# A change to a kernel

A Trainium2 kernel in raw Bass. Each change is traced through the code before it is run; then its result is given, and at the end why.

## The inputs

From the reference program:

~~~python
D_MODEL = 1024
BATCH = 1
SEQ = 512
DEPTH = 2
GRID_W = 64
CTX_LEN = 256
ATTN_HEADS = 4
ATTN_HEAD_DIM = 64
ATTN_V_DIM = 2 * ATTN_HEAD_DIM
ATTN_WIDTH = ATTN_HEADS * ATTN_V_DIM
QK_WIDTH = ATTN_HEADS * 2 * ATTN_HEAD_DIM
POOL_WINDOWS = (2, 4, 8, 16)
POOL_WIDTH = D_MODEL // 4
POOL_GROUP = POOL_WIDTH // len(POOL_WINDOWS)
CONV_WIDTH = D_MODEL // 4
CONV_KERNEL = 31
CONV_PAD = CONV_KERNEL // 2
MIX_WIDTH = ATTN_WIDTH + POOL_WIDTH + CONV_WIDTH
IN_WIDTH = 2 * QK_WIDTH + ATTN_WIDTH + POOL_WIDTH + 2 * CONV_WIDTH
SPLITS = (QK_WIDTH, 2 * QK_WIDTH, 2 * QK_WIDTH + ATTN_WIDTH,
          2 * QK_WIDTH + ATTN_WIDTH + POOL_WIDTH,
          2 * QK_WIDTH + ATTN_WIDTH + POOL_WIDTH + CONV_WIDTH)
FFN_HIDDEN = ((8 * D_MODEL + 3 * 256 - 1) // (3 * 256)) * 256
ROPE_THETA = 10000.0
EPS = 1e-6
BLOCK_Q = 128
DEPTH_2 = 1
V_HEAD_DIM = 128
QK_NOPE_DIM = 128
QK_ROPE_DIM = 64
Q_LORA_RANK = 256
KV_LORA_RANK = 256
MLA_HEADS = D_MODEL // (2 * V_HEAD_DIM)
def setup_inputs(seed=0):
    out = dict(first_inputs(seed))
    for name, value in second_inputs(seed + 1).items():
        if name != "x":
            out[name + "_2"] = value
    return out
def setup_inputs(seed=0):
    import zlib
    import numpy as np
    out = dict(_drawn_inputs(seed))
    spreads = {}
    factors = {'b_mod': 3.061,
     'norm1_g': 8.0,
     'q_norm_g': 8.0,
     'k_norm_g': 8.0,
     'lambda_q1': 6.71,
     'lambda_k1': 8.0,
     'lambda_q2': 27.064,
     'lambda_k2': 2.846,
     'subln_g': 46.277,
     'pool_scale': 8.0,
     'conv_dw_b': 64.0,
     'conv_ln_g': 64.0,
     'conv_ln_b': 64.0,
     'norm2_g': 6.446,
     'ctx_2': 6.376,
     'c_ctx_2': 2.701,
     'b_mod_2': 2.929,
     'g_norm_mix_2': 4.187,
     'g_norm_ffn_2': 16.298,
     'g_q_norm_2': 24.841,
     'w_uq_2': 3.503,
     'g_kv_norm_2': 24.499,
     'lb_fwd_2': 8.0,
     'lb_bwd_2': 8.0,
     'g_hgrn_norm_2': 44.445}
    for name, (base, spread) in spreads.items():
        noise = np.random.default_rng([zlib.crc32(name.encode()), seed]).standard_normal(out[name].shape)
        drawn = base * np.exp(spread * noise) if base else spread * noise
        out[name] = __import__('jax').numpy.asarray(drawn.astype(out[name].dtype))
    for name, factor in factors.items():
        out[name] = (out[name] * factor).astype(out[name].dtype)
    return out
~~~

## The kernel

This version passes the check below. Parts that the changes do not touch are left out, as marked.

~~~python
import math
from contextlib import ExitStack
import numpy as np
import concourse.bass as bass
from concourse import mybir
F32 = mybir.dt.float32
F32R = mybir.dt.float32r
I32 = mybir.dt.int32
ALU = mybir.AluOpType
ACT = mybir.ActivationFunctionType
AXX = mybir.AxisListType.X
P = 128
D = 1024
KD = D // P
# ... lines 15 to 32 left out
CHUNK = 64
# ... lines 34 to 36 left out
A_N1, A_N2, A_SUB, A_PS, A_DWB, A_LNG, A_LNB = 0, 16, 32, 34, 38, 42, 46
A_GM, A_GF, A_GQ, A_GKV, A_LBF, A_LBB, A_GHN, A_GFIN = 50, 58, 66, 68, 70, 78, 86, 87
A_C, A_CC, A_C2, A_CC2, A_ROWS = 95, 103, 111, 119, 127
B_DW, B_QG, B_KG = 0, 124, 126
C_ID, C_ONE, C_BLK, C_SWA, C_SWB, C_MF, C_MB, C_INVI, C_INVE, C_EPS, C_N = (
    0, 128, 256, 384, 512, 640, 768, 896, 898, 930, 932)
def constants():
# ... lines 44 to 53 left out
    for t in range(2):
        for half in range(2):
            w = WINDOWS[2 * t + half]
            rows = slice(64 * half, 64 * half + 64)
            c[rows, C_INVI + t] = np.float32(1.0 / w)
            left = [min(w, j + w - w // 2) for j in range(WPAD)]
            right = [min(w, WPAD - j + w // 2) for j in range(WPAD)]
            c[rows, C_INVE + 16 * t:C_INVE + 16 * t + 16] = (w / np.array(left + right)).astype(np.float32)
# ... lines 62 to 78 left out
def program(nc, a, out, layers=3):
# ... lines 80 to 102 left out
    mods_first = [(0, j) for j in range(8)]
# ... lines 104 to 114 left out
    mod_order = mods_first + [m for n, m in straight if n < base_ffn[0]]
# ... lines 116 to 118 left out
    mod_at = {m: i for i, m in enumerate(mod_order)}
    def mod_both(m):
        return m[0] == 0 or m[1] < 8
    mod_block = {m: n for n, m in straight}
    mod_ops = [0]
    for m in mod_order:
        mod_ops.append(mod_ops[-1] + (0 if m in mods_first else 2 * KD if mod_both(m) else KD))
    FFN_MODS = {0: 8, GROUPS[0]: 8 + GROUPS[0], HID // P - GROUPS[3]: MODN - GROUPS[3]}
    w_mod = [a["w_mod"][0], a["w_mod"][1], a["w_mod_2"][0]]
    b_mod = [a["b_mod"][0], a["b_mod"][1], a["b_mod_2"][0]]
# ... lines 129 to 150 left out
    with ctx:
        def sb(name, shape, dt=F32, scope=ctx):
            return scope.enter_context(nc.sbuf_tensor(name, shape, dt))
        def sem(name):
            return ctx.enter_context(nc.semaphore(name))
# ... lines 156 to 160 left out
        cond = sb("cond", [P, 2, KD, 2])
# ... lines 162 to 167 left out
        mod_bias = sb("mod_bias", [P, 2, 256])
# ... lines 169 to 177 left out
        mod_w = sb("mod_w", [P, 2, 2048])
# ... lines 179 to 197 left out
        with ExitStack() as s:
            l_square = sb("l_square", [P, 2, TOK], F32, s)
            l_root = sb("l_root", [P, 2, TOK], F32, s)
            l_tmp = sb("l_tmp", [P, TOK], F32, s)
        with ExitStack() as s:
            qk_sq = sb("qk_sq", [P, 2, TOK], F32, s)
            qk_g = sb("qk_g", [P, 2, LAT], F32, s)
            qk_cos = sb("qk_cos", [P, 2, LAT], F32, s)
            qk_wide = sb("qk_wide", [P, 2, TOK // P, 2, DH], F32, s)
            qk_sin = sb("qk_sin", [P, LAT], F32, s)
        with ExitStack() as s:
            y_out = sb("y_out", [P, LAT // P, D], F32, s)
        h_lo = sb("h_lo", [P, KD, TOK], F32R)
        with ExitStack() as s:
            vec_a = sb("vec_a", [P, P], F32, s)
# ... lines 213 to 218 stand in the diff
            xg = sb("xg", [P, 2, TOK], F32, s)
            hid_hi = sb("hid_hi", [P, GROUPS[0], TOK], F32R, s)
            hid_lo = sb("hid_lo", [P, GROUPS[0], TOK], F32R, s)
        with ExitStack() as s:
            qk = sb("qk", [P, 8, TOK], F32, s)
            v_nat = sb("v_nat", [P, TOK // P, 512], F32, s)
            u_pool = sb("u_pool", [P, 2, POOL_W], F32, s)
            u_conv = sb("u_conv", [P, 2, CONV_W], F32, s)
            with ExitStack() as s2:
                conv_acc = sb("conv_acc", [P, 2, CONV_W - 2 * PAD], F32, s2)
        with ExitStack() as s:
            cq = sb("cq", [P, 2, LAT], F32, s)
            ckv = sb("ckv", [P, 2, TOK], F32, s)
            kpe = sb("kpe", [P, TOK], F32, s)
            hq = sb("hq", [P, HEADS, LAT], F32, s)
# ... lines 234 to 236 left out
        mod_flat = mod_w[:, :, :].rearrange("p s n -> p (s n)")
# ... lines 238 to 240 left out
        ctx2_in = mod_w[:, 0, :].rearrange("p (t d) -> p t d", d=D)
        w_ukv = mod_w[:, 0, :].rearrange("p (k n) -> p k n", k=2)
        o_mla = mod_w[:, 1, :].rearrange("p (h t) -> p h t", h=HEADS)
        w_uq = f_back[:, 0:1536].rearrange("p (k n) -> p k n", k=2)
        mix_out = f_back[:, 1536:2560].rearrange("p (s t) -> p s t", s=2)
        v_l = v_h
        mix_sq = [cq[:, 0, :], cq[:, 1, :], ckv[:, 0, 0:LAT], ckv[:, 1, 0:LAT]]
        def g_part(at, size):
            return g_buf[:, at:at + size]
        g_sum, g_tail, g_l, g_n = (g_part(TOK * k, TOK) for k in range(4))
        g_q1, g_q2, g_k = (g_part(4 * TOK + LAT * k, LAT) for k in range(3))
        g_state = g_part(4 * TOK + 3 * LAT, 1024)
        g_decay, g_ref, g_last = (g_part(4 * TOK + 3 * LAT + 1024 + 16 * k, NCH) for k in range(3))
        g_mask = rot[:, 0, :]
        ffn_sg = xg
        ffn_h = sq
        ps = ctx.enter_context(nc.psum_tensor("ps", [P, 4096], F32))
        ident = const[:, C_ID:C_ID + P]
        ones = const[:, C_ONE:C_ONE + P]
        eps = const[:, C_EPS:C_EPS + 1]
        const_in, vec_in, x_in_done, rot_in = sem("const_in"), sem("vec_in"), sem("x_in_done"), sem("rot_in")
# ... lines 262 to 267 stand in the diff
        w_landed = [sem("w_landed0"), sem("w_landed1")]
        hi_ready, lo_ready, gemm_done = sem("hi_ready"), sem("lo_ready"), sem("gemm_done")
        psum_free = [sem("psum_free0"), sem("psum_free1")]
        n_sq, n_ss, n_std, n_xg, n_hi, n_h = (sem("n_sq"), sem("n_ss"), sem("n_std"), sem("n_xg"), sem("n_hi"),
                                              sem("n_h"))
        n_added, n_spread, n_turned = sem("n_added"), sem("n_spread"), sem("n_turned")
        conv_sg = sem("conv_sg")
        p_ctx = sem("p_ctx")
        p_sq, p_gain, p_ss, p_std, p_inv, p_spread, p_turned, p_swap, p_cos, p_sin, p_rot, p_done = (
            sem("p_sq"), sem("p_gain"), sem("p_ss"), sem("p_std"), sem("p_inv"), sem("p_spread"), sem("p_turned"),
            sem("p_swap"), sem("p_cos"), sem("p_sin"), sem("p_rot"), sem("p_done"))
        at_s, at_max, at_exp, at_a = sem("at_s"), sem("at_max"), sem("at_exp"), sem("at_a")
        at_t, at_copied, at_pv, at_saved = sem("at_t"), sem("at_copied"), sem("at_pv"), sem("at_saved")
        pad_ready, pool_ready = sem("pad_ready"), sem("pool_ready")
        m_sq, m_ss, m_std, m_o, m_hi, m_lo = (sem("m_sq"), sem("m_ss"), sem("m_std"), sem("m_o"), sem("m_hi"),
                                              sem("m_lo"))
# ... lines 284 to 313 left out
        def mod_part(ring, part, both):
            if part and both:
                return mod_ctx[:, ring, :]
            return mod_w[:, ring, 1024 * part:1024 * part + 256]
        MOD_AT = 1792
        def mod_save(copy, n):
            ms = mods_with.get(n, [])
            if ms:
                l, j = ms[0]
                at = 2048 * (n % 2) + MOD_AT
                copy(modc[:, l % 2, 2 * j:2 * (j + len(ms)), :],
                     ps[:, at:at + 4 * len(ms)].rearrange("p (e c) -> p e c", c=2)).then_inc(mod_saved, len(ms))
        def f_base(l, g0):
            return l * (HID // P) + g0
        ED = 2 * HEADS
        XT_STEPS = 12
        q_scale = 1.0 / math.sqrt(192)
# ... lines 331 to 362 stand in the diff
                        sp.wait_ge(gemm_done, base_in[before[0]])
                cols = slice(256 * j, 256 * j + 256)
                sp.dma_start(mod_w[:, i % 2, :].rearrange("p (k n) -> p k n", n=256),
                             w_mod[l][:, cols].rearrange("(k p) n -> p k n", p=P)).then_inc(mod_landed[i % 2], 16)
                sp.dma_start(mod_bias[0:1, i % 2, :], b_mod[l][cols].rearrange("(o n) -> o n", o=1)
                             ).then_inc(mod_landed[i % 2], 16)
            def load_in(l, b):
                n = base_in[l] + b
                s = n % 2
                if n >= 2:
                    sp.wait_ge(lo_ready, n - 1)
                w = in_width(l, b)
                to = raw[:, s, 0:KD * w].rearrange("p (k n) -> p k n", n=w)
                pieces = in_pieces(l, b)
                at = 0
                for first, width in pieces:
                    src = w_in[l][:, first:first + width].rearrange("(k p) n -> p k n", p=P)
                    if len(pieces) == 2:
                        sp.dma_start(to[:, :, at:at + width], src).then_inc(w_landed[s], 16)
                    else:
                        sp.dma_start(to[:, 0:4, :], src[:, 0:4, :]).then_inc(w_landed[s], 16)
                        sp.dma_start(to[:, 4:8, :], src[:, 4:8, :]).then_inc(w_landed[s], 16)
                    at += width
            def load_cols(n, s, weights, cols, k):
                sp.wait_ge(lo_ready, n - 1)
                to = raw[:, s, 0:k * 256].rearrange("p (k n) -> p k n", n=256)
# ... lines 389 to 401 stand in the diff
                    if b < n_in[l] and (l > 0 or b >= 2):
                        load_in(l, b)
                    for m in mods_with.get(base_in[l] + b - 1, []):
                        load_mod(m)
                if l < 2:
                    if l == 0:
                        sp.wait_ge(pad_ready, 1)
                    else:
                        sp.wait_ge(pw_ps, 2 * l)
                    for g in range(4):
                        half = 64 * (g % 2)
                        sp.dma_start(pool_wt[half:half + 64, g // 2, half:half + 64], a["pool_w"][l][g]).then_inc(pw_in, 16)
                for b in range(2):
                    load_cols(base_out[l] + b, b, w_out[l], slice(256 * b, 256 * b + 256), KD)
                if l == 1 and layers == 3:
                    sp.wait_ge(gemm_done, base_in[1] + 10)
                    sp.dma_start(ctx2_in, a["ctx_2"][0].rearrange("(t p) d -> p t d", p=P)).then_inc(ctx2_landed, 16)
                for m in mods_with.get(base_out[l], []):
                    load_mod(m)
# ... lines 421 to 431 left out
                for b in range(1, 4):
                    for m in mods_with.get(base_out[l] + b, []):
                        load_mod(m)
                if l == 1 and layers == 3:
                    sp.wait_ge(xt_done, XT_STEPS + 4)
                for b_up, b_down, g0, g in ffn_blocks(l):
                    with sp.Fori(0, g // 2) as i:
                        for s in range(2):
# ... lines 440 to 442 left out
                            for half, weights in ((0, w_gate[l]), (128, w_up[l])):
                                sp.dma_start(to[:, :, half:half + 128],
                                             weights[:, cols].rearrange("(k p) n -> p k n", p=P)
                                             ).then_inc(w_landed[s], 16)
                        if ffn_mods(l, g0):
                            j = FFN_MODS[g0]
                            sp.wait_ge(gemm_done, i * 2 + b_up)
                            for s in range(2):
                                cols = bass.ds(i * 512 + 256 * (j + s), 256)
                                sp.dma_start(mod_w[:, s, :].rearrange("p (k n) -> p k n", n=256),
                                             w_mod[l + 1][:, cols].rearrange("(k p) n -> p k n", p=P)
                                             ).then_inc(mod_landed[s], 16)
                                sp.dma_start(mod_bias[0:1, s, :], b_mod[l + 1][cols].rearrange("(o n) -> o n", o=1)
                                             ).then_inc(mod_landed[s], 16)
# ... lines 457 to 468 left out
        def token_columns(pe, at, square, tiles, first, last):
            for j in range(tiles):
                ins = pe.matmul(ps[:, at + j:at + j + 1], square[:, P * j:P * j + P], ones[:, 0:1],
# ... lines 472 to 493 left out
        def attention_pe(pe, l, scores, values):
            us, nc_ = units[l], comps[l]
            def score(u, c):
# ... lines 497 to 502 left out
                for k0, kw in pieces:
                    for j, (q, keys) in enumerate(terms):
# ... lines 505 to 586 left out
        def attention_dve(dve, l, link, background):
# ... lines 588 to 601 left out
            for u, v in enumerate(us):
# ... lines 603 to 617 left out
        def conv_tap(engine, l, t, k, done):
# ... lines 619 to 621 left out
            if k == 0:
                b = col_a[:, A_DWB + 2 * l + t:A_DWB + 2 * l + t + 1]
# ... lines 624 to 655 left out
        def last_layer_pe(pe, products, products_nat, block_ready):
# ... lines 657 to 666 left out
            for h in range(HEADS):
                for d in range(2):
# ... lines 669 to 675 left out
                    half = CHUNK // 2
                    early, late = (0, half) if d == 0 else (half, 0)
                    for c in range(NCH_LAT):
                        row = CHUNK * (c % 2)
                        for q0, k0, kw in ((late, 0, CHUNK), (early, early, half)):
                            q = CHUNK * c + q0
                            ins = pe.matmul(ps[row + k0:row + k0 + kw, 3072 + q:3072 + q + half],
                                            g_k[:, CHUNK * c + k0:CHUNK * c + k0 + kw], g_q2[:, q:q + half],
# ... lines 684 to 686 left out
                    for c in ORDER[d][:-1]:
                        rows = slice(CHUNK * (c % 2), CHUNK * (c % 2) + CHUNK)
                        ins = pe.matmul(ps[:, state_at(c):state_at(c) + P], g_n[rows, P * (c // 2):P * (c // 2) + P],
                                        v_h[rows, c // 2, P * h:P * h + P], start=True, stop=True)
# ... lines 691 to 706 left out
            for i, width in enumerate((LAT, TOK)):
# ... lines 708 to 714 left out
            for i, width in enumerate((LAT, TOK)):
# ... lines 716 to 754 left out
            def scores(u, c):
                half = slice(64 * (u["h"] % 2), 64 * (u["h"] % 2) + 64)
                return [(q_nope[:, u["h"], u["q"]:u["q"] + P], lambda k0, kw: k_nope[:, u["h"], k0:k0 + kw]),
                        (q_rope[half, u["h"] // 2, u["q"]:u["q"] + P], lambda k0, kw: kpe[half, k0:k0 + kw])]
# ... lines 759 to 767 left out
        def last_layer_act(act, next_hi, split_hi):
# ... lines 769 to 813 left out
            for i, (src, width, count) in enumerate(((cq, LAT, 256), (ckv, TOK, 256))):
# ... lines 815 to 850 left out
        def last_layer_dve(dve, link):
            for d, r in enumerate((A_LBF, A_LBB)):
# ... lines 853 to 876 left out
            for h in range(HEADS):
                for d in range(2):
# ... lines 879 to 908 left out
                    for j, c in enumerate(ORDER[d][:-1]):
# ... lines 910 to 919 left out
            for i, (src, width, gain) in enumerate(((cq, LAT, A_GQ), (ckv, TOK, A_GKV))):
# ... lines 921 to 924 left out
            for i, (src, width, gain) in enumerate(((cq, LAT, A_GQ), (ckv, TOK, A_GKV))):
# ... lines 926 to 950 left out
            for h in range(HEADS):
                dve.wait_ge(m_turned, 8 + h + 1)
                dve.scalar_tensor_tensor(hq[:, h, :], hq[:, h, :], col_a[:, A_GHN:A_GHN + 1], ps[:, 512 * h:512 * h + LAT],
# ... lines 954 to 964 left out
        def _(pool):
            def split_lo(n, s, floats):
                pool.wait_ge(hi_ready, n + 1)
                pool.tensor_tensor(w_lo[:, s, 0:floats], raw[:, s, 0:floats], w_hi[:, s, 0:floats].bitcast(F32),
                                   ALU.subtract).then_inc(lo_ready, 1)
            steps = [0]
            def link(ins):
                steps[0] += 1
                ins.then_inc(pool_step, 1)
                pool.wait_ge(pool_step, steps[0])
            pool.memset(mod_bias[:, :, :], 0.0).then_inc(bias_clear, 1)
            pool.memset(pool_wt[:, :, :], 0.0).then_inc(pad_ready, 1)
            for l in range(layers):
                for b in range(2):
                    split_lo(base_in[l] + b, b, block_floats(base_in[l] + b))
                if l < 2:
                    if l == 0:
                        pool.wait_ge(xt_done, XT_STEPS)
                    else:
                        pool.wait_ge(gemm_done, base_in[l])
                    pool.memset(u_pool[:, :, :], 0.0).then_inc(pad_ready, 1)
                    pool.memset(u_conv[:, :, :], 0.0).then_inc(pad_ready, 1)
                if l == 2:
                    pool.wait_ge(p_rot, 16)
                    link(pool.memset(g_mask, 1.0))
                    pool.memset(g_mask.rearrange("p (c t) -> p c t", t=CHUNK)[:, :, 0:1], 0.0).then_inc(mask_ready, 1)
                    pool.wait_ge(mod_saved, len(mod_at))
                    for d in range(2):
                        pool.memset(g_masked[:, d, :], 0.0).then_inc(mask_ready, 1)
                for b in range(2, n_in[l]):
                    split_lo(base_in[l] + b, b % 2, block_floats(base_in[l] + b))
                for b in range(2):
                    split_lo(base_out[l] + b, b, KD * 256)
                if l < 2:
                    pool.wait_ge(rot_in, 16)
                    for i in range(8):
# ... lines 1001 to 1016 left out
                    for first, length in ((POOL_LAT, LAT), (POOL_CTX, CTX))[:len(parts[l])]:
                        for buf, rows in ((win_s, slice(0, 64)), (win_t, slice(64, 128))):
                            for side, at in ((0, first), (8, first + length - WPAD)):
                                edge = buf[rows, :, at:at + WPAD]
                                fac = const[rows, C_INVE:C_INVE + 32].rearrange("p (t e) -> p t e", t=2)
# ... lines 1022 to 1037 left out
        def _(act):
# ... lines 1039 to 1064 left out
            def last_blocks(ni, n0):
                for b in range(4):
                    next_hi(n0 + b)
                    if b >= 1:
                        squares_of_block(ni, n0, b - 1)
                squares_of_block(ni, n0, 3)
            def norm(ni):
                T = norm_tokens(ni)
                act.wait_ge(n_ss, ni + 1)
                act.activation(n_root[:, 0:T // P], ps[:, 0:T // P], ACT.Sqrt, bias=eps, scale=1.0 / D).then_inc(n_std, 1)
                if ni == 6:
                    return
                l, which = ni // 2, ni % 2
                for m in range(KD):
                    act.wait_ge(n_xg, KD * ni + m + 1)
                    for c, (t0, tw) in enumerate(spans(T)):
# ... lines 1081 to 1086 stand in the diff
                    act.activation(cond[:, k, :, c], col_a[:, r:r + KD], ACT.Silu).then_inc(cond_ready, 1)
            act.wait_ge(lam_sum, 1)
            act.activation(lam_exp[:, :], ps[:, 3072:3076], ACT.Exp).then_inc(lam_e, 1)
            for l in range(layers):
                T = tok_all[l]
                if l == 0:
                    act.wait_ge(x_ready, XT_STEPS)
                    for m in range(KD):
                        norm_square(0, m)
                    for n in range(2):
                        split_hi(n, n, block_floats(n))
                norm(2 * l)
                if l == 2:
                    last_layer_act(act, next_hi, split_hi)
                else:
                    for b in range(10):
# ... lines 1103 to 1115 left out
                    def qk_square(i):
# ... lines 1117 to 1125 left out
                        gain = col_b[:, (B_QG if i < 4 else B_KG) + l:(B_QG if i < 4 else B_KG) + l + 1]
# ... lines 1127 to 1155 left out
                    for t in range(2):
                        act.wait_ge(pw_ps, 2 * l + t + 1)
                        act.activation(h_hi[:, 4 + t, 0:T], ps[:, 1024 * (t + 1):1024 * (t + 1) + T], ACT.Copy,
                                       scale=col_a[:, A_PS + 2 * l + t:A_PS + 2 * l + t + 1]).then_inc(m_hi, 1)
# ... lines 1160 to 1181 left out
                    for t in range(2):
                        act.wait_ge(c_yn, 2 * l + t + 1)
                        k = 2 * l + t
                        for t0, tw in parts[l]:
                            at = t0 + (PAD if t0 else 0)
                            ins = act.activation(mix_f[:, t, t0:t0 + tw], conv_acc[:, t, at:at + tw], ACT.Silu,
                                                 bias=col_a[:, A_LNB + k:A_LNB + k + 1],
                                                 scale=col_a[:, A_LNG + k:A_LNG + k + 1])
# ... lines 1190 to 1221 left out
        def _(dve):
# ... lines 1223 to 1227 left out
            def mod_step(m, before):
                if m:
                    dve.wait_ge(mod_sum, mod_at[m] + 1)
# ... lines 1231 to 1241 left out
            def norm_add(ni, m):
                T = norm_tokens(ni)
                dve.wait_ge(n_sq, KD * ni + m + 1)
                if m >= 2:
                    dve.wait_ge(n_added, (KD - 1) * ni + m - 1)
                dve.tensor_tensor(n_acc[:, 0:T], n_acc[:, 0:T], sq[:, m % 2, 0:T], ALU.add).then_inc(n_added, 1)
            def add_block(ni, b):
                for m in (2 * b, 2 * b + 1):
                    if m:
                        norm_add(ni, m)
            def norm(ni, gain, mods_needed):
# ... lines 1253 to 1267 left out
                def low(m):
                    dve.wait_ge(n_hi, KD * ni + m + 1)
                    for c, (t0, tw) in enumerate(spans(T)):
# ... lines 1271 to 1274 left out
                for m in range(KD):
# ... lines 1276 to 1281 left out
                    for c, (t0, tw) in enumerate(spans(T)):
# ... lines 1283 to 1291 left out
            def mod_multiply(layer, both, ring, landed, base):
                dve.wait_ge(mod_landed[ring], landed)
                for step in range(2 * KD if both else KD):
                    part = 1 - step % 2 if both else step % 2
                    tile = step // 2 if both else KD // 2 * part + step // 2
                    c = part if both else 0
                    w, to = mod_w[:, ring, 256 * tile:256 * tile + 256], mod_part(ring, part, both)
                    by = cond[:, layer // 2, tile, c:c + 1]
                    if step >= 2:
                        dve.wait_ge(mod_mul, base + (step - 1))
                    elif step == 1 and both:
                        dve.wait_ge(mod_mul, base + 1)
                    if step >= 2:
                        ins = dve.scalar_tensor_tensor(to, w, by, to, ALU.mult, ALU.add)
                    elif both or step == 0:
                        ins = dve.scalar_tensor_tensor(to, w, by, mod_bias[:, ring, :], ALU.mult, ALU.add)
                    else:
                        ins = dve.tensor_scalar(to, w, by, None, ALU.mult)
                    ins.then_inc(mod_mul, 1)
# ... lines 1311 to 1317 stand in the diff
                    for c, (t0, tw) in enumerate(sp_):
                        xt = x[:, bass.ds(pair * 4 + (2 * s + t), 1), t0:t0 + tw].squeeze(1)
                        gate = modc_flat[:, bass.ds(pair * 8 + (96 * (l % 2) + 2 * (chunk + 2 * s + t) + c), 1)]
                        at = 2048 * s + 1024 * t + t0
                        ins = dve.scalar_tensor_tensor(xt, ps[:, at:at + tw], gate, xt, ALU.mult, ALU.add)
                ins.then_inc(psum_free[s], 1)
            dve.wait_ge(vec_t, 1)
            dve.tensor_copy(col_a[:, :], ps[:, 2048:2048 + A_ROWS]).then_inc(cols_ready, 1)
            dve.wait_ge(vec_t, 2)
            dve.tensor_copy(col_b[:, :], ps[:, 2560:2560 + P]).then_inc(cols_ready, 1)
            dve.wait_ge(vec_t, 3)
            dve.tensor_copy(col_c[:, :], ps[0:64, 3072:3080]).then_inc(cols_ready, 1)
            dve.wait_ge(cols_ready, 3)
            for k in range(2):
                dve.tensor_tensor(lam_prod[:, 2 * k:2 * k + 2], col_c[:, 4 * k:4 * k + 2], col_c[:, 4 * k + 2:4 * k + 4],
                                  ALU.mult).then_inc(lam_mul, 1)
            for l in range(2):
                dve.tensor_scalar(gsub[:, l:l + 1], col_a[:, A_SUB + l:A_SUB + l + 1], 1.0 - LAMBDA_INIT[l], None, ALU.mult)
            for s in range(XT_STEPS):
                tt, half = s // 2, s % 2
                dve.wait_ge(xt_done, s + 1)
                dve.tensor_copy(x[:, 4 * half:4 * half + 4, tt * P:(tt + 1) * P],
                                ps[:, 512 * (s % 4):512 * (s % 4) + 512].rearrange("p (k t) -> p k t", t=P)
                                ).then_inc(x_ready, 1)
            dve.wait_ge(lam_e, 1)
# ... lines 1343 to 1355 stand in the diff
                else:
                    for b in range(10):
                        n = base_in[l] + b
                        bank = 2048 * (n % 2)
                        mods_multiply(n)
                        if b < 4:
                            continue
                        dve.wait_ge(gemm_done, n + 1)
                        if b >= 8:
                            dve.wait_ge(conv_sg, 2 * l + b - 7)
                        mod_save(dve.tensor_copy, n)
                        if b < 6:
                            ins = dve.tensor_copy(v_nat[:, :, 256 * (b - 4):256 * (b - 3)],
                                                  ps[:, bank:bank + 1536].rearrange("p (t n) -> p t n", n=256))
                        elif b < 8:
                            dve.wait_ge(pad_ready, 2 * l + 2)
# ... lines 1372 to 1406 left out
                    def window_means():
                        dve.wait_ge(pool_ready, l + 1)
                        for t in range(2):
                            for win, rows in ((win_s, slice(0, 64)), (win_t, slice(64, 128))):
                                for t0, tw in parts[l]:
                                    at = POOL_CTX if t0 else POOL_LAT
                                    u = u_pool[rows, t, at:at + tw]
                                    ins = dve.scalar_tensor_tensor(u, win[rows, t, at:at + tw],
                                                                   const[rows, C_INVI + t:C_INVI + t + 1], u,
# ... lines 1416 to 1421 left out
                    if l == 1 and layers == 3:
                        for s in range(4):
                            tt, half = s // 2, s % 2
                            dve.wait_ge(xt_done, XT_STEPS + s + 1)
                            dve.tensor_copy(x[:, 4 * half:4 * half + 4, LAT + tt * P:LAT + (tt + 1) * P],
# ... lines 1427 to 1440 left out
                    for t in range(2):
                        dve.wait_ge(m_hi, 8 * l + 1 + t)
                        dve.scalar_tensor_tensor(h_lo[:, 4 + t, 0:T], ps[:, 1024 * (t + 1):1024 * (t + 1) + T],
                                                 col_a[:, A_PS + 2 * l + t:A_PS + 2 * l + t + 1],
# ... lines 1445 to 1471 left out
                        dve.tensor_tensor(h_lo[:, 6 + t, 0:T], mix_f[:, t, 0:T], h_hi[:, 6 + t, 0:T].bitcast(F32),
                                          ALU.subtract).then_inc(m_lo, 1)
                for b in range(4):
                    if b >= 1:
                        mods_multiply(base_out[l] + b)
                    dve.wait_ge(gemm_done, base_out[l] + b + 1)
                    mod_save(dve.tensor_copy, base_out[l] + b)
                    add_to_x(b // 2, base_out[l] + b % 2, b % 2, l, 16, parts[l])
                    if b >= 1:
                        add_block(2 * l + 1, b - 1)
                add_block(2 * l + 1, 3)
                norm(2 * l + 1, (A_N2, A_N2 + 8, A_GF)[l], (24, 48, 72)[l])
                for b_up, b_down, g0, g in ffn_blocks(l):
                    with dve.Fori(0, g // 2) as i:
                        for s in range(2):
                            f = i * 2 + (f_base(l, g0) + s)
# ... lines 1488 to 1494 stand in the diff
                                dve.tensor_copy(modc_lat[:, bass.ds(i * 4 + (48 * ((l + 1) % 2) + 2 * (j + s)), 2), :],
                                                ps[:, 2048 * s + MOD_AT:2048 * s + MOD_AT + 2].unsqueeze(2)
                                                ).then_inc(mod_saved, 1)
                            dve.tensor_tensor(ffn_h[:, s, 0:T], ffn_sg[:, s, 0:T], ps[:, 2048 * s + 1024:2048 * s + 1024 + T],
                                              ALU.mult).then_inc(psum_free[s], 1)
                            dve.wait_ge(f_hi, f + 1)
                            tile = bass.ds(i * 2 + s, 1)
                            dve.tensor_tensor(hid_lo[:, tile, 0:T], ffn_h[:, s:s + 1, 0:T],
                                              hid_hi[:, tile, 0:T].bitcast(F32), ALU.subtract).then_inc(f_lo, 1)
                    if g0 + g < HID // P:
                        with dve.Fori(0, 2) as i:
                            for s in range(2):
                                add_to_x(i, b_down + s, s, l, 40, parts[l])
                        continue
                    for b in range(4):
# ... lines 1510 to 1512 left out
                    add_block(2 * l + 2, 3)
            if layers == 3:
                norm(6, A_GFIN, 0)
        @block.tensor
        def _(pe):
            def mod_step(m, before):
                if before:
                    pe.wait_ge(mod_copied, mod_at[before] + 1)
                    for e in range(2):
                        ins = pe.matmul(ps[:, 3840 + 2 * e:3842 + 2 * e], mod_row[:, mod_at[before] % 2, P * e:P * e + P],
                                        ident[0:2, 0:2], start=True, stop=True)
                    if not m:
                        ins.then_inc(mod_cols, 1)
                if m:
                    l, j = m
# ... lines 1528 to 1538 stand in the diff
                    mod_step(m, before)
            def norm(ni, next_block):
                pe.wait_ge(psum_free[0], next_block // 2) if next_block else None
                T = norm_tokens(ni)
                pe.wait_ge(n_added, (KD - 1) * (ni + 1))
                token_columns(pe, 0, n_acc, T // P, True, True).then_inc(n_ss, 1)
                pe.wait_ge(psum_free[1], next_block // 2) if next_block else None
                pe.wait_ge(n_spread, ni + 1)
                for j in range(T // P):
                    ins = pe.transpose(ps[:, RSTD_AT + P * j:RSTD_AT + P * j + P], n_wide[:, j, :], ident)
                ins.then_inc(n_turned, 1)
            def mod_part_sum(s, k, ring, both):
                at = 2048 * s + MOD_AT + 4 * k
                for e in range(2):
                    for part in range(2):
                        to = at + 2 * e + part if both else at + e
                        ins = pe.matmul(ps[:, to:to + 1], mod_part(ring, part, both)[:, P * e:P * e + P], ones[:, 0:1],
                                        start=(both or part == 0), stop=(both or part == 1))
                return ins
            def mods_sum(n):
# ... lines 1559 to 1561 left out
                def run():
                    for k, m in enumerate(ms):
                        pe.wait_ge(mod_mul, mod_ops[mod_at[m] + 1])
                        ins = mod_part_sum(n % 2, k, mod_at[m] % 2, mod_both(m))
# ... lines 1566 to 1569 left out
            def products(s, k_tiles, width, sp_, hi, lo, k_ready=None, then=None, order=None):
                wh, wl = views(s, k_tiles, width)
                for t in range((width + P - 1) // P):
                    cols = slice(t * P, min(width, t * P + P))
                    m = cols.stop - cols.start
                    for at_k, k in enumerate(order or range(k_tiles)):
                        if t == 0 and k_ready:
                            k_ready(at_k)
                        for j, (w, v) in enumerate(((wh, hi), (wh, lo), (wl, hi))):
# ... lines 1579 to 1585 left out
            def products_nat(s, width, tiles, then=None):
                wh, wl = views(s, KD, width)
                for t in range(tiles):
                    rows = slice(t * P, t * P + P)
                    for k in range(KD):
                        for j, (w, v) in enumerate(((wh, h_hi), (wh, h_lo), (wl, h_hi))):
                            ins = pe.matmul(ps[:, 2048 * s + width * t:2048 * s + width * (t + 1)], v[:, k, rows],
# ... lines 1593 to 1601 left out
            pe.wait_ge(vec_in, 16 * vec_dmas)
            pe.transpose(ps[:, 2048:2048 + A_ROWS], vec_a[0:A_ROWS, :], ident[0:A_ROWS, 0:A_ROWS]).then_inc(vec_t, 1)
            pe.transpose(ps[:, 2560:2560 + P], vec_b[:, :], ident).then_inc(vec_t, 1)
            pe.transpose(ps[0:64, 3072:3080], vec_c[:, :], ident[0:8, 0:8]).then_inc(vec_t, 1)
            pe.wait_ge(x_in_done, 32)
            for s in range(XT_STEPS):
                tt, half = s // 2, s % 2
                if s >= 4:
                    pe.wait_ge(x_ready, s - 3)
                for k in range(4):
                    f = (4 * half + k) * P
# ... lines 1613 to 1615 left out
            pe.matmul(ps[:, 3072:3076], ones[0:64, :], lam_prod[:, :], start=True, stop=True).then_inc(lam_sum, 1)
            pe.wait_ge(cond_ready, 4)
            mod_list(mods_first)
            for l in range(layers):
# ... lines 1620 to 1623 left out
                else:
# ... lines 1625 to 1690 left out
                    for t in range(2):
                        ins = over(ones, lambda t0, tw: conv_acc[:, t, t0 + (PAD if t0 else 0):t0 + (PAD if t0 else 0) + tw],
# ... lines 1693 to 1723 left out
                for b_up, b_down, g0, g in ffn_blocks(l):
                    def mods_at(i, s):
                        def run():
                            m = mod_at[l + 1, FFN_MODS[g0]]
                            pe.wait_ge(mod_mul, i * (2 * KD) + (mod_ops[m] + (s + 1) * KD))
# ... lines 1729 to 1756 left out
_INS = ["x", "c", "ctx", "c_ctx", "w_mod", "b_mod", "norm1_g", "w_in", "q_norm_g", "k_norm_g", "lambda_q1", "lambda_k1",
        "lambda_q2", "lambda_k2", "subln_g", "pool_w", "pool_scale", "conv_dw_w", "conv_dw_b", "conv_ln_g", "conv_ln_b",
        "w_out", "norm2_g", "w_ffn_in", "w_ffn_out", "c_2", "ctx_2", "c_ctx_2", "w_mod_2", "b_mod_2", "g_norm_mix_2",
        "g_norm_ffn_2", "w_in_2", "g_q_norm_2", "w_uq_2", "g_kv_norm_2", "w_ukv_2", "lb_fwd_2", "lb_bwd_2",
        "g_hgrn_norm_2", "w_out_2", "w_gate_2", "w_up_2", "w_down_2", "g_final_2"]
# ... lines 1762 to 1776 left out
~~~

## The check

Each version is built for the chip and then run in the instruction-level simulator with its race detector on. The run must end, and the outputs must be finite and agree with the reference within bounds. A version can fail by a data race, a semaphore race, a deadlock, NaN or inf, wrong values, a read of memory that it has not written, or a refusal by the build. The simulator fills memory that was never written with NaN and refuses most reads of bytes that still belong to an earlier tile.

## Change 1, to the kernel above

~~~diff
--- before.py
+++ after.py
@@ -213,6 +213,9 @@
             vec_b = sb("vec_b", [P, P], F32, s)
             vec_c = sb("vec_c", [8, 64], F32, s)
             x_in = sb("x_in", [P, TOK // P, D], F32, s)
+            mod_w0 = sb("mod_w0", [P, 2, 2048], F32, s)
+            mod_bias0 = sb("mod_bias0", [1, 2048], F32, s)
+        first_w = [mod_w[:, 0, :], mod_w[:, 1, :], mod_w0[:, 0, :], mod_w0[:, 1, :]]
         with ExitStack() as s:
             sq = sb("sq", [P, 2, TOK], F32, s)
             n_wide = sb("n_wide", [P, TOK // P, P], F32, s)
@@ -262,6 +265,8 @@
         vec_t, cols_ready, cond_ready = sem("vec_t"), sem("cols_ready"), sem("cond_ready")
         lam_mul, lam_sum, lam_e = sem("lam_mul"), sem("lam_sum"), sem("lam_e")
         xt_done, x_ready = sem("xt_done"), sem("x_ready")
+        first_landed = [sem(f"first_landed{k}") for k in range(4)]
+        first_bias = sem("first_bias")
         mod_landed = [sem("mod_landed0"), sem("mod_landed1")]
         mod_sum, mod_copied, mod_cols = sem("mod_sum"), sem("mod_copied"), sem("mod_cols")
         mod_saved, mod_mul, bias_clear = sem("mod_saved"), sem("mod_mul"), sem("bias_clear")
@@ -331,32 +336,21 @@
         @block.sync
         def _(sp):
             sp.dma_start(const[:, :], a["const"]).then_inc(const_in, 16)
-            rows = [("norm1_g", A_N1, 16), ("norm2_g", A_N2, 16), ("subln_g", A_SUB, 2), ("pool_scale", A_PS, 4),
-                    ("conv_dw_b", A_DWB, 4), ("conv_ln_g", A_LNG, 4), ("conv_ln_b", A_LNB, 4),
-                    ("g_norm_mix_2", A_GM, 8), ("g_norm_ffn_2", A_GF, 8), ("g_q_norm_2", A_GQ, 2),
-                    ("g_kv_norm_2", A_GKV, 2), ("lb_fwd_2", A_LBF, 8), ("lb_bwd_2", A_LBB, 8),
-                    ("g_hgrn_norm_2", A_GHN, 1)]
-            for name, r, k in rows:
-                sp.dma_start(vec_a[r:r + k, :], a[name].rearrange("l (m p) -> (l m) p", p=P)).then_inc(vec_in, 16)
-            for name, r in (("g_final_2", A_GFIN), ("c_ctx", A_CC), ("c_ctx_2", A_CC2)):
-                sp.dma_start(vec_a[r:r + 8, :], a[name].rearrange("(m p) -> m p", p=P)).then_inc(vec_in, 16)
-            for name, r in (("c", A_C), ("c_2", A_C2)):
-                sp.dma_start(vec_a[r:r + 8, :], a[name].rearrange("b (m p) -> (b m) p", p=P)).then_inc(vec_in, 16)
-            sp.dma_start(vec_b[0:124, :], a["conv_dw_w"].rearrange("l k (t p) -> (l k t) p", p=P)).then_inc(vec_in, 16)
-            for name, r in (("q_norm_g", B_QG), ("k_norm_g", B_KG)):
-                for half in range(2):
-                    sp.dma_start(vec_b[r:r + 2, 64 * half:64 * half + 64], a[name]).then_inc(vec_in, 16)
-            for i, name in enumerate(("lambda_q1", "lambda_k1", "lambda_q2", "lambda_k2")):
-                sp.dma_start(vec_c[2 * i:2 * i + 2, :], a[name]).then_inc(vec_in, 16)
             sp.dma_start(x_in[:, 0:4, :], a["x"][0].rearrange("(t p) d -> p t d", p=P)).then_inc(x_in_done, 16)
             sp.dma_start(x_in[:, 4:6, :], a["ctx"][0].rearrange("(t p) d -> p t d", p=P)).then_inc(x_in_done, 16)
+            def load_first_mod(i):
+                if i >= 4:
+                    sp.wait_ge(mod_sum, i - 3)
+                sp.dma_start(first_w[i % 4].rearrange("p (k n) -> p k n", n=256),
+                             w_mod[0][:, 256 * i:256 * i + 256].rearrange("(k p) n -> p k n", p=P)
+                             ).then_inc(first_landed[i % 4], 16)
             def load_mod(m):
                 l, j = m
                 i = mod_at[m]
                 if i >= 2:
                     before = mod_order[i - 2]
                     if before in mods_first:
-                        sp.wait_ge(mod_sum, i - 1)
+                        sp.wait_ge(mod_sum, len(mods_first))
                     elif before in mod_block:
                         sp.wait_ge(gemm_done, mod_block[before] + 1)
                     else:
@@ -389,13 +383,14 @@
                 src = weights[:, cols].rearrange("(k p) n -> p k n", p=P)
                 sp.dma_start(to[:, 0:k // 2, :], src[:, 0:k // 2, :]).then_inc(w_landed[s], 16)
                 sp.dma_start(to[:, k // 2:k, :], src[:, k // 2:k, :]).then_inc(w_landed[s], 16)
-            sp.wait_ge(bias_clear, 1)
-            for m in mods_first[:2]:
-                load_mod(m)
+            sp.dma_start(mod_bias0[0:1, :], b_mod[0][0:2048].rearrange("(o n) -> o n", o=1)).then_inc(first_bias, 16)
+            for i in range(4):
+                load_first_mod(i)
             for b in range(2):
                 load_in(0, b)
-            for m in mods_first[2:]:
-                load_mod(m)
+            for i in range(4, len(mods_first)):
+                load_first_mod(i)
+            sp.wait_ge(bias_clear, 1)
             sp.dma_start(rot[:, :, :], a["rot_a"]).then_inc(rot_in, 16)
             for l in range(layers):
                 for b in range(n_in[l] + 1):
@@ -1081,6 +1076,23 @@
                         ins = act.activation(h_hi[:, m, t0:t0 + tw], xg[:, m % 2, t0:t0 + tw], ACT.Identity,
                                              bias=modc[:, l % 2, 24 * which + m, c:c + 1])
                     ins.then_inc(n_hi, 1)
+            rows = [("norm1_g", A_N1, 16), ("norm2_g", A_N2, 16), ("subln_g", A_SUB, 2), ("pool_scale", A_PS, 4),
+                    ("conv_dw_b", A_DWB, 4), ("conv_ln_g", A_LNG, 4), ("conv_ln_b", A_LNB, 4),
+                    ("g_norm_mix_2", A_GM, 8), ("g_norm_ffn_2", A_GF, 8), ("g_q_norm_2", A_GQ, 2),
+                    ("g_kv_norm_2", A_GKV, 2), ("lb_fwd_2", A_LBF, 8), ("lb_bwd_2", A_LBB, 8),
+                    ("g_hgrn_norm_2", A_GHN, 1)]
+            for name, r, k in rows:
+                act.dma_start(vec_a[r:r + k, :], a[name].rearrange("l (m p) -> (l m) p", p=P)).then_inc(vec_in, 16)
+            for name, r in (("g_final_2", A_GFIN), ("c_ctx", A_CC), ("c_ctx_2", A_CC2)):
+                act.dma_start(vec_a[r:r + 8, :], a[name].rearrange("(m p) -> m p", p=P)).then_inc(vec_in, 16)
+            for name, r in (("c", A_C), ("c_2", A_C2)):
+                act.dma_start(vec_a[r:r + 8, :], a[name].rearrange("b (m p) -> (b m) p", p=P)).then_inc(vec_in, 16)
+            act.dma_start(vec_b[0:124, :], a["conv_dw_w"].rearrange("l k (t p) -> (l k t) p", p=P)).then_inc(vec_in, 16)
+            for name, r in (("q_norm_g", B_QG), ("k_norm_g", B_KG)):
+                for half in range(2):
+                    act.dma_start(vec_b[r:r + 2, 64 * half:64 * half + 64], a[name]).then_inc(vec_in, 16)
+            for i, name in enumerate(("lambda_q1", "lambda_k1", "lambda_q2", "lambda_k2")):
+                act.dma_start(vec_c[2 * i:2 * i + 2, :], a[name]).then_inc(vec_in, 16)
             act.wait_ge(cols_ready, 3)
             for k, (lat, cx) in enumerate(((A_C, A_CC), (A_C2, A_CC2))):
                 for c, r in enumerate((lat, cx)):
@@ -1311,7 +1323,7 @@
             def mods_multiply(n):
                 for m in mods_with.get(n, []):
                     i = mod_at[m]
-                    mod_multiply(m[0], mod_both(m), i % 2, 32 * (i // 2 + 1), mod_ops[i])
+                    mod_multiply(m[0], mod_both(m), i % 2, 32 * ((i - len(mods_first)) // 2 + 1), mod_ops[i])
             def add_to_x(pair, n0, s, l, chunk, sp_):
                 dve.wait_ge(gemm_done, pair * 2 + (n0 + 1))
                 for t in range(2):
@@ -1343,13 +1355,12 @@
             for l in range(2):
                 link(dve.scalar_tensor_tensor(lam[:, l:l + 1], lam_exp[:, l:l + 1], LAMBDA_INIT[l],
                                               lam_exp[:, 2 + l:3 + l], ALU.add, ALU.subtract))
+            for m in range(1, KD):
+                norm_add(0, m)
             mod_list(mods_first)
             dve.wait_ge(cond_ready, 4)
             for l in range(layers):
                 T = tok_all[l]
-                if l == 0:
-                    for m in range(1, KD):
-                        norm_add(0, m)
                 norm(2 * l, (A_N1, A_N1 + 8, A_GM)[l], (8, 48, 72)[l])
                 if l == 2:
                     last_layer_dve(dve, link)
@@ -1488,7 +1499,7 @@
                             if ffn_mods(l, g0):
                                 j = FFN_MODS[g0]
                                 m = mod_at[l + 1, j]
-                                mod_multiply(l + 1, False, s, i * 32 + 32 * (m // 2 + 1),
+                                mod_multiply(l + 1, False, s, i * 32 + 32 * ((m - len(mods_first)) // 2 + 1),
                                              i * (2 * KD) + (mod_ops[m] + s * KD))
                             dve.wait_ge(f_silu, f + 1)
                             if ffn_mods(l, g0):
@@ -1528,11 +1539,12 @@
                     i = mod_at[m]
                     if i and not before:
                         pe.wait_ge(mod_saved, i)
-                    pe.wait_ge(mod_landed[i % 2], 32 * (i // 2 + 1))
+                    pe.wait_ge(first_landed[i % 4], 16 * (i // 4 + 1))
+                    pe.wait_ge(first_bias, 16)
                     for k in range(KD):
-                        pe.matmul(ps[0:2, 3584:3840], cond[:, l // 2, k, :], mod_w[:, i % 2, 256 * k:256 * k + 256],
+                        pe.matmul(ps[0:2, 3584:3840], cond[:, l // 2, k, :], first_w[i % 4][:, 256 * k:256 * k + 256],
                                   start=(k == 0), stop=False)
-                    pe.matmul(ps[0:2, 3584:3840], ones[0:1, 0:2], mod_bias[0:1, i % 2, :], start=False, stop=True
+                    pe.matmul(ps[0:2, 3584:3840], ones[0:1, 0:2], mod_bias0[0:1, 256 * i:256 * i + 256], start=False, stop=True
                               ).then_inc(mod_sum, 1)
             def mod_list(ms):
                 for m, before in zip(ms + [None], [None] + ms):
~~~

### Trace

1. The hunks in order.
 - Allocation: adds `mod_w0` [P,2,2048] and `mod_bias0` [1,2048] to the scope of `vec_a`, `vec_b`, `vec_c`, `x_in`, and a list `first_w` of four views.
 - Semaphores: adds `first_landed[0..3]` and `first_bias`.
 - SP: the small `rows` loads leave this queue. `load_first_mod` appears, and `load_mod` waits `mod_sum` for 8 when its ring predecessor is a first mod.
 - SP order: bias load, mods 0..3, `load_in(0,0)` and `load_in(0,1)`, mods 4..7, then the `bias_clear` wait.
 - ScalarE: issues the small loads before `cols_ready`.
 - VectorE: `mods_multiply` counts from `i - len(mods_first)`, the FFN twin likewise, and `norm_add(0, m)` moves in front of `mod_list(mods_first)`.
 - TensorE: `mod_step` reads `first_w` and `mod_bias0`, waiting on the new semaphores.

2. Small loads. `vec_in` still gets the same number of increments of 16, and TensorE waits `16 * vec_dmas`, the full total. Moving them to the ScalarE queue needs no order among them. The writes to `vec_a` start the kernel, before anything else uses those bytes. ScalarE then waits `cols_ready` 3, which needs TensorE and VectorE; in the printed lines TensorE waits before that for `vec_in`, whose loads ScalarE issues ahead of this wait, and neither waits on anything else of ScalarE. Closed.

3. The four-slot ring. Mods 0..3 land in slots 0..3. Mod 4 waits `mod_sum` 1, mod 5 waits 2, mod 7 waits 4: each equals the completion of the last matmul that read the slot. TensorE waits `first_landed[i % 4]` for 16 (i < 4) and 32 (i = 4..7). The second increment on a slot is issued only after its first was consumed, so two loads never share a count. `first_bias` reaches 16 once. Operands: `mod_bias0[0:1, 256*i:...]` and `ones[0:1, 0:2]` both start at partition 0, with widths 2 and 256. Legal.

4. Later mods. Mod index 8 has `before = mod_order[6]`, a first mod, and waits `mod_sum` 8; index 9 waits the same. `mod_w[:, 0/1, :]` is therefore free. Each later mod adds 32 to `mod_landed[ring]`; index 8 waits 32*((8-8)//2+1) = 32, index 10 waits 64. Before the change the first eight gave four rounds per ring; the subtraction of 8 removes exactly those. The FFN formula shifts alike. `mod_bias` is memset by GpSimd and `bias_clear` is now waited after the first mods but before any `load_mod`. This agrees, since first mods no longer write `mod_bias`.

5. Does the moved `norm_add` deadlock? VectorE now waits `n_sq` 2..8 before `mod_list`. ScalarE makes these after `x_ready` 12, which VectorE has already given, and after its `lam_sum`/Exp, given by TensorE before its `mod_list`. The `link` steps for lambda stand before the move and wait `lam_e`. Nothing on that chain needs a mod result. No cycle.

6. Where do the new buffers lie? The scopes after `h_lo` start at the same byte, as the nested `ExitStack` scopes show. With TOK = 512 + 256 = 768, per partition from that base:
 - `vec_a` 0–512, `vec_b` 512–1024, `vec_c` 1024–1280, `x_in` 6*1024*4 = 24576 B, 1280–25856.
 - `mod_w0` 16384 B, 25856–42240 (slot 0 up to 34048, slot 1 from 34048), `mod_bias0` 8192 B, 42240–50432.
 
 Two other scopes on those bytes:
 - `sq` 0–6144, `n_wide` to 9216, `xg` to 15360, then `hid_hi`/`hid_lo`.
 - `qk` 8*768*4 = 24576 B, 0–24576; `v_nat` 6*512*4 = 12288 B, 24576–36864; `u_pool` from 36864; `u_conv` after it.
 
 `u_pool` is two rows of POOL_W floats with POOL_W at least 768 (it holds LAT and CTX), so at least 6144 B, to 43008 or beyond. It covers 36864–42240 of `mod_w0` slot 1 and the head of `mod_bias0`. `u_conv` covers more of `mod_bias0`. Space is unlikely to grow: the qk scope alone passes 50432 with `conv_acc`.

7. Early writers of these bytes. `sq` and `xg` end below 25856, so ScalarE's `norm_square` cannot touch `mod_w0`; it touches `vec_*`/`x_in`, which are done by `cols_ready` and `x_ready` 12. `v_nat`, `qk` and `hid_*` come after `norm(0)`, which needs mods. The remaining writer is GpSimd at l = 0: `split_lo` for blocks 0 and 1, `pool.wait_ge(xt_done, XT_STEPS)`, then `pool.memset(u_pool[:, :, :], 0.0)` and `pool.memset(u_conv[:, :, :], 0.0)`.

8. Does anything order that memset after the reads of mods 3 and 7? `xt_done` 12 is reached by TensorE before its `mod_list`, so it says nothing of mods. `split_lo` waits `hi_ready` 1 and 2, from ScalarE's `split_hi(n, n, ...)`, after `norm_square(0, m)` for eight m. `sq` has two slots, so those squares lean on VectorE's adds. In the old order the adds came after `mod_list(mods_first)`, so that dependence ran through the mods. The new order runs `norm_add(0, 1..7)` ahead of `mod_list`, and this link is gone. The other dependence of `split_hi` is the weight landing, which SP issues after mods 0..3 only and before mods 4..7. Issue order is no completion order anyway: the Trainium skill says DMAs on one engine or queue are ordered only by the completion semaphore.

9. Followed through: mod 7 writes `first_w[3]` = `mod_w0[:, 1, :]` (34048–42240) after `mod_sum` 4, while the GpSimd memset writes 36864–42240 after `hi_ready` 2 and `xt_done` 12. Neither waits on the other. TensorE's reads of slot 3 for mods 3 and 7, and of `mod_bias0` for each mod, are equally unordered with the memsets. The bodies of `split_hi` and `norm_square` are left out, but their visible inputs carry no `mod_sum`.

10. Weighing. The ring, counts and operands hold. The fault is the aliasing of `mod_w0`/`mod_bias0` with `u_pool`/`u_conv`, unordered on every schedule once the adds move. If it went unseen, cleared bias or weights and dirty pads would give wrong values, but the race detector should meet it first. The forecast is a data race between GpSimd's memset and the first-mod loads or matmuls.

Verdict before the run: it fails with a data race (chance of passing: 10 in 100).

### Result

The version failed with a data race.

~~~text
RaceCondition: Single-core race (core 0)
WRITE(u_pool) without proper synchronization with prior op READ(mod_bias0) which is PE instruction #61, but this WRITE is only synchronized with PE instructions through #52.
Prior Instruction I-9334 :  PE Matmult out=[dt.float32@ps_set+3584:[[4096, 2], [1, 256]]] in=[dt.float32@mod_bias0_set:[[2048, 1], [1, 256]], dt.float32@const_set+128:[[932, 1], [1, 2]]] start_tensor_calc=False stop_tensor_calc=True tile_size=(32, 32) tile_position=(0, 0)  update:S[mod_sum]++1
Current Instruction I-1303 :  PL Memset wait:S[xt_done]>=12 out=[dt.float32@u_pool_set:[[1600, 128], [1, 1600]]] mode=Const constant=0  update:S[pad_ready]++1
~~~

## Trying a fix

Steps 8 and 9 found this. GpSimd's `u_pool` memset (I-1303) waits `xt_done` 12 and is synchronized with TensorE through #52, while TensorE's #61 (I-9334), the first mod, reads `mod_bias0`. GpSimd needs `mod_sum` 8 before both memsets.

~~~diff
--- before.py
+++ after.py
@@ -976,4 +976,5 @@
                     if l == 0:
                         pool.wait_ge(xt_done, XT_STEPS)
+                        pool.wait_ge(mod_sum, len(mods_first))
                     else:
                         pool.wait_ge(gemm_done, base_in[l])
~~~

The eighth `mod_sum` follows every read of `first_w` and `mod_bias0`, and through `first_landed` and `first_bias` every load of them, so both memsets become ordered. No printed wait of the first mods needs this GpSimd step: `bias_clear` and `pad_ready` 1 come earlier, so no cycle shows. No buffer or count changes. The remaining risk is a second race behind this one, in lines left out; the other printed users of those bytes follow the products. Chance of passing: 88 in 100.

The patched version passed the check.

The pass confirms that waiting for `mod_sum` 8 orders the memsets after the first mods; the patched version was not run on a chip. The patch cures the fault. Mod 7 reads `mod_w0` slot 1, so no lower count would do for `u_pool`. It gives up the overlap of GpSimd's two memsets with the first mods; the `split_lo` work behind them needs ScalarE's `norm(0)` first, which already needs the mods. Moving the adds back behind `mod_list` would probably order the memsets too, but that rests on left-out lines and takes back a part of the change.

## Why change 1 failed

Bytes that two scopes share need an order from the last access of the old buffer to the first write of the new one. The message shows the `u_pool` memset ordered after TensorE only through #52, while #61, the last matmul of the first mod, reads `mod_bias0` on the same bytes. Before the change the first mods used only `mod_w` and `mod_bias`, which lie outside these scopes, and `x_in` ended at 25856, below `u_pool`.

The Trainium skill's architecture page calls unsynchronised concurrent access a real hazard, so a chip could get cleared biases or weights, or dirty pads (not run).

The trace in hindsight. Steps 6 to 9 decided it and hold: the byte layout, then the memset behind only `xt_done` and `split_lo`. Step 6 had `u_pool` reach "43008 or beyond"; the message's 1600 floats give 43264. Step 8 inferred that the squares wait on the adds, and what `split_hi` waits for, since those bodies are left out; the message shows that the mod read it names was not covered. Steps 9 and 10 also named `mod_w0` slot 1, mod 7's load and `u_conv`; the message names only `u_pool` against `mod_bias0`, and the patched version orders all of them by `mod_sum` 8.

To carry over. When a change puts a new buffer into a scope whose bytes a later scope reuses, add up both layouts and find, for the first write of each engine or DMA on the reused bytes, an order, direct or through a chain of waits, that covers the last access of the new buffer. Check too whether a reordering in the same change removed an order that another chain supplied.
